# A change to a kernel

A Trainium2 kernel in Tile. Each change is traced through the code before it is run; then its result is given, and at the end why.

## The inputs

From the reference program:

~~~python
D_MODEL = 1024
BATCH = 1
SEQ = 1024
DEPTH = 2
N_A = DEPTH // 2
N_B = DEPTH - N_A
N_VRES = max(N_A - 1, 0)
HEAD_DIM = 64
N_HEADS = D_MODEL // HEAD_DIM
D_FF = 4 * D_MODEL
DECAY_LORA = 64
AAA_LORA = 64
MV_LORA = 32
GATE_LORA = 160
Q_BLOCK = 128
N_MOD = 6
NORM_EPS = 1e-6
GN_EPS = 64e-5
L2_EPS = 1e-12
kernel_name = 'yoco_rwkv7_fox_hybrid'
_drawn_inputs = setup_inputs
def setup_inputs(seed: int = 0) -> dict:
    key = jax.random.key(seed)
    keys = iter(jax.random.split(key, 48))
    f32 = jnp.float32
    def nrm(shape, scale):
        return jax.random.normal(next(keys), shape, f32) * scale
    def unif(shape, lo, hi):
        return jax.random.uniform(next(keys), shape, f32, lo, hi)
    D = D_MODEL
    return {
        'x': nrm((BATCH, SEQ, D), 1.0),
        'c': nrm((BATCH, D), 1.0),
        'mod_w': nrm((DEPTH, D, N_MOD * D), 0.2 * D ** -0.5),
        'mod_b': nrm((DEPTH, N_MOD * D), 0.01),
        'norm_mix_g': 1.0 + nrm((DEPTH, D), 0.02),
        'norm_mlp_g': 1.0 + nrm((DEPTH, D), 0.02),
        'mlp_up': nrm((DEPTH, D, D_FF), D ** -0.5),
        'mlp_down': nrm((DEPTH, D_FF, D), D_FF ** -0.5),
        'rw_mu': unif((N_A, 6, D), 0.0, 1.0),
        'rw_wr': nrm((N_A, D, D), D ** -0.5),
        'rw_wk': nrm((N_A, D, D), D ** -0.5),
        'rw_wv': nrm((N_A, D, D), D ** -0.5),
        'rw_wo': nrm((N_A, D, D), D ** -0.5),
        'rw_w0': unif((N_A, D), -6.0, 0.0),
        'rw_w1': nrm((N_A, D, DECAY_LORA), D ** -0.5),
        'rw_w2': nrm((N_A, DECAY_LORA, D), 0.1 * DECAY_LORA ** -0.5),
        'rw_a0': nrm((N_A, D), 0.1),
        'rw_a1': nrm((N_A, D, AAA_LORA), D ** -0.5),
        'rw_a2': nrm((N_A, AAA_LORA, D), 0.1 * AAA_LORA ** -0.5),
        'rw_g1': nrm((N_A, D, GATE_LORA), D ** -0.5),
        'rw_g2': nrm((N_A, GATE_LORA, D), GATE_LORA ** -0.5),
        'rw_kk': 0.85 + nrm((N_A, D), 0.02),
        'rw_ka': 1.0 + nrm((N_A, D), 0.02),
        'rw_rk': nrm((N_A, N_HEADS, HEAD_DIM), 0.1),
        'rw_lnw': 1.0 + nrm((N_A, D), 0.02),
        'rw_lnb': nrm((N_A, D), 0.01),
        'rw_v0': 1.0 + nrm((N_VRES, D), 0.02),
        'rw_v1': nrm((N_VRES, D, MV_LORA), D ** -0.5),
        'rw_v2': nrm((N_VRES, MV_LORA, D), 0.1 * MV_LORA ** -0.5),
        'kv_norm_g': 1.0 + nrm((D,), 0.02),
        'kv_mod_w': nrm((D, 2 * D), 0.2 * D ** -0.5),
        'kv_mod_b': nrm((2 * D,), 0.01),
        'kv_w': nrm((D, 2 * D + N_HEADS), D ** -0.5),
        'kv_fb': unif((N_HEADS,), 1.0, 5.0),
        'kv_kg': 1.0 + nrm((HEAD_DIM,), 0.02),
        'fx_wqg': nrm((N_B, D, 2 * D), D ** -0.5),
        'fx_qg': 1.0 + nrm((N_B, HEAD_DIM), 0.02),
        'fx_wo': nrm((N_B, D, D), D ** -0.5),
        'final_g': 1.0 + nrm((D,), 0.02),
    }
def setup_inputs(seed=0):
    import zlib
    import numpy as np
    out = dict(_drawn_inputs(seed))
    spreads = {}
    factors = {'norm_mix_g': 2.76,
     'rw_w1': 8.0,
     'rw_w2': 8.0,
     'rw_kk': 4.916,
     'rw_ka': 4.842,
     'rw_lnw': 5.403,
     'rw_lnb': 24.213,
     'kv_norm_g': 8.0,
     'kv_mod_b': 8.0,
     'kv_kg': 8.0,
     'fx_qg': 8.0,
     'final_g': 23.912,
     'norm_mlp_g': 3.259}
    for name, (base, spread) in spreads.items():
        noise = np.random.default_rng([zlib.crc32(name.encode()), seed]).standard_normal(out[name].shape)
        drawn = base * np.exp(spread * noise) if base else spread * noise
        out[name] = __import__('jax').numpy.asarray(drawn.astype(out[name].dtype))
    for name, factor in factors.items():
        out[name] = (out[name] * factor).astype(out[name].dtype)
    return out
~~~

## The kernel

This version passes the check below. Parts that the changes do not touch are left out, as marked.

~~~python
from contextlib import ExitStack
import concourse.bass as bass
import concourse.tile as tile
from concourse import mybir
F32 = mybir.dt.float32
F32R = mybir.dt.float32r
BF16 = mybir.dt.bfloat16
AF = mybir.ActivationFunctionType
ALU = mybir.AluOpType
AX = mybir.AxisListType
PSUM = bass.MemoryType.PSUM
T = 1024
HT = 512
D = 1024
KT = 8
NH = 16
HD = 64
# ... lines 18 to 52 left out
class K:
# ... lines 54 to 67 left out
    def bank(self):
        p, tag, n = self.banks[self.nbank % len(self.banks)]
        self.nbank += 1
        return p.tile([128, HT], F32, name=tag, tag=tag, bufs=n)
    def small(self):
        p, tag, n = self.smalls[self.nsmall % len(self.smalls)]
        self.nsmall += 1
        return p.tile([128, HT], F32, name=tag, tag=tag, bufs=n)
# ... lines 76 to 84 left out
    def mm3(self, ps, wh, wl, hs, k, first, last):
        mm = self.nc.tensor.matmul
        for p, (_, hh, hl) in zip(ps, hs):
            mm(out=p, lhsT=wh, rhs=hh[k], start=first, stop=False)
        for p, (_, hh, hl) in zip(ps, hs):
            mm(out=p, lhsT=wh, rhs=hl[k], start=False, stop=False)
        for p, (_, hh, hl) in zip(ps, hs):
            mm(out=p, lhsT=wl, rhs=hh[k], start=False, stop=last)
# ... lines 93 to 95 left out
    def beside(self, g, other, n):
        due = 0.0
        while True:
# ... lines 99 to 103 left out
            self.take(other, int(due))
            due -= int(due)
    def take(self, g, n):
        for _ in range(n):
            next(g, None)
    def proj(self, hs, src, mts, evac, lead=1):
        mts = list(mts)
        for g in [mts[:lead]] + [[m] for m in mts[lead:]]:
            w = [self.load_w(src(m)) for m in g]
            ps = [[self.bank() for _ in hs] for _ in g]
# ... lines 114 to 124 left out
    def mod(self, src, n0, bcol, out):
        nc = self.nc
        mp, bufs, n = self.mod_pool
        for c in range(0, D, n):
# ... lines 129 to 138 left out
            ps = self.small()
# ... lines 140 to 158 left out
    def rms_g(self, x, out, groups=(3, 7)):
        nc = self.nc
        ps = self.small()
# ... lines 162 to 181 left out
    def pool(self, es, name, bufs=1, side="left", space=None):
        kw = dict(space=space) if space else {}
        return es.enter_context(self.tc.tile_pool(name=name, bufs=bufs, side=side, **kw))
    def run(self, stop=99):
        tc, nc, ap = self.tc, self.nc, self.ap
        V, S = nc.vector, nc.scalar
        with ExitStack() as es:
# ... lines 189 to 200 left out
            V.memset(self.eps64, HD * EPS)
# ... lines 202 to 216 left out
            V.tensor_scalar(out=self.kg8, in0=self.col("kg"), scalar1=HD ** 0.5, scalar2=None, op0=ALU.mult)
            self.md = cp.tile([128, 112], F32, name="md")
            self.A = cp.tile([128, 40], F32, name="A")
            self.G = cp.tile([128, 32], F32, name="G")
# ... lines 221 to 224 left out
            self.Vd = dt("Vd", [T, D])
# ... lines 226 to 230 left out
            self.Ld = dt("Ld", [2 * KT, 128, 8, HD])
# ... lines 232 to 245 left out
            self.zt = zp.tile([128, T], F32, name="zt")
            self.sv = zp.tile([128, KT, HD], F32, name="sv")
# ... lines 248 to 256 left out
            def beside():
# ... lines 258 to 266 left out
                yield from self.proj([hs], wo, range(KT), self.residual(x, self.G[:, 0:8]), lead=2)
# ... lines 268 to 283 left out
            with ExitStack() as e2:
                self.mod_pool = self.pool(e2, "mp"), 2, D
                hs = self.gated(1, hp1)
                self.take(m0, self.ND[0])
                self.drain(self.proj([hs], wo, range(KT), self.residual(x, self.G[:, 0:8]), lead=2))
                m1 = self.mlp(x, 0, (1,), hp1, md)
                self.take(m1, 2)
                self.take(m0, self.ND[1])
                self.drain(m0)
                self.take(m1, 40)
                for j in range(6):
                    self.drain(self.layer_mod(1, j))
                    self.take(m1, 40)
                for j in range(2):
                    self.drain(self.mod(ap["kvmodw"], j * D, PC["kvmodb"] + j * 8, self.md[:, 96 + j * 8:104 + j * 8]))
                    self.take(m1, 40)
                for o, j in ((16, 2), (24, 5)):
                    V.tensor_scalar(out=self.G[:, o:o + 8], in0=self.mdc(1, j), scalar1=1.0, scalar2=None, op0=ALU.add)
                self.gains(self.col("nmix1", 0, 8), self.mdc(1, 1), self.A[:, 16:24])
                self.gains(self.col("nmlp1", 0, 8), self.mdc(1, 4), self.A[:, 24:32])
                self.gains(self.col("kvg", 0, 8), self.md[:, 104:112], self.A[:, 32:40])
                self.take(m1, 100)
                rs = self.rs = [xq.tile([128, HT], F32, name=f"rs{j}") for j in range(2)]
                self.rms(x[0], rs[0])
                kv = self.norm_half(x, 0, rs[0], self.A[:, 32:40], self.md[:, 96:104], hp)
                q0 = self.norm_half(x, 0, rs[0], self.A[:, 16:24], self.mdc(1, 0), hp2)
                self.drain(m1)
            eg.close()
            for n in self.dbg:
                self.tap(n, getattr(self, n))
            if self.tap_x(x, stop, 3):
                ed.close()
                return
            ev = self.pool(e3, "evq", 2, side="right")
            def queries():
                yield from self.query(q0, ev)
                q1 = self.norm_half(x, 1, rs[1], self.A[:, 16:24], self.mdc(1, 0), hp)
                yield from self.query(q1, ev)
            q = queries()
            self.phase_kv(x, rs, kv, hp1, q, ev)
            eh.close()
            ex.close()
            if stop <= 4:
                return
            self.phase_fox(q, pg)
            e3.close()
            self.phase_out(x, hp, pg, es)
    def norm_half(self, x, j, rs, A, sh, hp):
        hh = [hp.tile([128, HT], F32R, name="hh", tag="hh") for k in range(KT)]
# ... lines 333 to 339 stand in the diff
    SG = 2
    EF = 1
    NG8 = 0.8
    UA = 7
    UC = 10
    NMW = 5
    NMA = 7
    KL = 4
    RP = 0
    MK = 0
    KA = 16
    NS0 = 40
    NS = 1.5
    NA = 2.2
    NW = (2, 2)
    NB = 5.4
    NC = 3
    NP = (3, 3, 3)
    PR = 2.2
    NG = 2
    ND = (20, 40)
    GATE = True
    def tap_x(self, x, stop, at):
        if stop == at:
            for j in range(2):
                for k in range(KT):
                    self.nc.sync.dma_start(out=self.ap["out"][k][:, j * HT:(j + 1) * HT], in_=x[j][k])
        return stop == at
    def load_x(self, pool, j):
        x = [pool.tile([128, HT], F32, name=f"x{j}{k}") for k in range(KT)]
        for k in range(KT):
            self.nc.sync.dma_start(out=x[k], in_=self.ap["xT"][k][:, j * HT:(j + 1) * HT])
        return x
    def phase_rwkv(self, es):
        tc, nc, ap = self.tc, self.nc, self.ap
        V, S, G = nc.vector, nc.scalar, nc.gpsimd
        hp1 = self.pool(es, "h1", side="right")
        ev = self.pool(es, "ev", 2, side="right")
        xj = self.pool(es, "xj", 8, side="right")
        al = hp1.tile([64, T], F32, name="al")
        h = [None, [hp1.tile([128, HT + 1], F32, name=f"hb{k}") for k in range(KT)]]
        eh = ExitStack()
        hp0 = self.pool(eh, "h0", side="right")
        lw = [hp0.tile([128, KT, n], F32, name=f"lw{n}{i}") for i, n in enumerate((128, 128, 32))]
        h[0] = [hp0.tile([128, HT + 1], F32, name=f"ha{k}") for k in range(KT)]
        pa = self.pool(eh, "pa", space=PSUM)
        banks, smalls = self.banks, self.smalls
        self.banks = banks * 2 + [(pa, "pk", 3)] * 3
        self.smalls = smalls + [(pa, "pmt", 1)]
        G.memset(self.zt[64:65], 1.0)
        with ExitStack() as ex:
            xp = self.pool(ex, "xin")
            x = [self.load_x(xp, 0), None]
            rs = [xp.tile([128, HT], F32, name=f"rs{j}") for j in range(2)]
            def norm_g(j):
                for k in range(KT):
                    if j == 0:
                        G.memset(h[0][k][:, 0:1], 0.0)
                    else:
                        G.tensor_copy(out=h[1][k][:, 0:1], in_=h[0][k][:, HT:HT + 1])
                    t = self.t()
                    V.scalar_tensor_tensor(out=t, in0=x[j][k], scalar=self.A[:, k:k + 1], in1=rs[j], op0=ALU.mult, op1=ALU.mult)
                    S.activation(out=h[j][k][:, 1:], in_=t, func=AF.Identity, bias=self.mdc(0, 0)[:, k:k + 1])
                    yield
            with ExitStack() as e2:
                self.mod_pool = self.pool(e2, "mp", side="right"), self.NMA, D
                self.rms(x[0], rs[0], range(KT))
                self.drain(self.layer_mod(0, 1))
                self.gains(self.col("nmix0", 0, 8), self.mdc(0, 1), self.A[:, 0:8])
                self.drain(self.layer_mod(0, 0))
            ex.enter_context(tc.issue_after(self.mod_load.ins))
            for t, n in zip(lw, ("wa1", "g1", "g1b")):
                nc.sync.dma_start(out=t, in_=ap[n])
            self.drain(norm_g(0))
            self.mod_pool = self.pool(eh, "mp2", side="right"), self.NMW, D
            def second():
                x[1] = self.load_x(xp, 1)
                yield from self.rms_g(x[1], rs[1])
                yield from norm_g(1)
            k = self.stream(h, 0, 2, xj, ev, al, self.KL)
            self.take(k, self.KA)
            k = self.both(self.lora_wa(h, 0, lw, al), k, 1)
            self.take(k, self.NS0)
            def mods():
                for i in (2, 3, 4, 5):
                    yield from self.layer_mod(0, i)
                V.tensor_scalar(out=self.G[:, 0:8], in0=self.mdc(0, 2), scalar1=1.0, scalar2=None, op0=ALU.add)
                V.tensor_scalar(out=self.G[:, 8:16], in0=self.mdc(0, 5), scalar1=1.0, scalar2=None, op0=ALU.add)
                self.gains(self.col("nmlp0", 0, 8), self.mdc(0, 4), self.A[:, 8:16])
            m = mods()
            if self.MK:
                with tc.issue_after(self.w_load.ins):
                    self.take(m, 2)
            self.beside(second(), k, self.NS)
            for _ in k:
                self.take(m, self.MK)
        r = self.stream(h, 0, 1, xj, ev, al)
        if self.RP:
            with tc.high_priority():
# ... lines 439 to 445 stand in the diff
            self.take(v, self.N0)
            eh.close()
        def dense():
            yield from v
            yield from self.lora_wa(h, 1, self.raw("wa1"), al)
            for i in (1, 2, 0):
                yield from self.stream(h, 1, i, xj, ev, al)
            yield from self.lora_g(h, 1, [0] + self.raw("g1", "g1b"))
        def rest():
            for _ in self.both(self.lora_g(h, 0, lw), r, 3):
                self.take(m, self.NMD)
                yield
            self.drain(m)
        return rest(), done, dense()
    def both(self, a, b, n):
        for _ in a:
            yield
            for _ in range(n):
                if next(b, 0) is None:
                    yield
        yield from b
    def raw(self, *names):
        w = []
        for n in names:
            m = self.ap[n].shape[2]
            w.append(self.wp.tile([128, KT, m], F32, name="wraw", tag="wraw", bufs=self.NW[0]))
            self.nc.sync.dma_start(out=w[-1], in_=self.ap[n])
        return w
    def lora_wa(self, h, j, lw, al):
        nc, S = self.nc, self.nc.scalar
        s = slice(j * HT, (j + 1) * HT)
        ps = self.bank()
        for k in range(KT):
            xx = self.shift(h[j][k])
            for i, o in ((1, 0), (4, 64)):
                nc.tensor.matmul(out=ps[o:o + 64], lhsT=lw[0][:, k, o:o + 64], rhs=self.mix(h[j][k], xx, i, k), start=k == 0, stop=k == KT - 1)
                yield
        S.activation(out=self.zt[0:64, s], in_=ps[0:64], func=AF.Tanh)
        S.copy(out=al[:, s], in_=ps[64:128])
    def lora_g(self, h, j, lw):
        nc, S = self.nc, self.nc.scalar
        s = slice(j * HT, (j + 1) * HT)
        ps = [self.bank() for _ in range(2)]
        for k in range(KT):
            xg = self.mix(h[j][k], self.shift(h[j][k]), 5, k)
            for p, w in ((ps[0], lw[1]), (ps[1][96:128], lw[2])):
                nc.tensor.matmul(out=p, lhsT=w[:, k], rhs=xg, start=k == 0, stop=k == KT - 1)
                yield
        g = self.t()
        for a, p in ((g, ps[0]), (self.zt[96:128, s], ps[1][96:128])):
# ... lines 496 to 498 left out
    def stream(self, h, half, which, xj, ev, al, lead=2):
        nc, ap = self.nc, self.ap
        V, S, PE = nc.vector, nc.scalar, nc.tensor
        ident = self.cst("ident")
        j = half
        s = slice(j * HT, (j + 1) * HT)
        def e(n, b=2):
            return ev.tile([128, HT], F32, name=n, tag=n, bufs=b)
        def evac_v(m, j, ps):
# ... lines 508 to 510 left out
            pt = self.small()
            for i in range(4):
                PE.transpose(out=pt[:, i * 128:(i + 1) * 128], in_=v[:, i * 128:(i + 1) * 128], identity=ident)
            ptv = pt.rearrange("p (g c) -> p g c", c=HD)
            mean = ev.tile([128, 8], F32, name="vm", tag="vm")
            V.tensor_reduce(out=mean, in_=ptv, axis=AX.X, op=ALU.add)
            V.tensor_scalar(out=mean, in0=mean, scalar1=1.0 / HD, scalar2=None, op0=ALU.mult)
            vc = e("e1").rearrange("p (g c) -> p g c", c=HD)
            V.tensor_tensor(out=vc, in0=ptv, in1=mean[:, :, None].broadcast_to([128, 8, HD]), op=ALU.subtract)
            nc.sync.dma_start(
                out=self.Vd.rearrange("(a p) d -> p a d", p=128)[:, j * 4:(j + 1) * 4, m * 128:(m + 1) * 128],
# ... lines 522 to 526 left out
        st = []
        def evac_k(m, j, ps):
            kr, kk = e("e0"), e("e1")
            S.copy(out=kr, in_=ps)
            S.activation(out=kk, in_=kr, func=AF.Square, scale=self.col("kk", m))
            pn = self.small()
            PE.matmul(out=pn, lhsT=self.cst("blk"), rhs=kk, start=True, stop=True)
            V.tensor_scalar(out=kk, in0=pn, scalar1=1e-24, scalar2=None, op0=ALU.max)
            st.append((m, kr, kk))
            if len(st) < 2:
                return
            for m, kr, kk in st:
                S.activation(out=kk, in_=kk, func=AF.Ln)
            for m, kr, kk in st:
                S.activation(out=kk, in_=kk, func=AF.Exp, scale=-0.5)
            for m, kr, kk in st:
                a2, at, kp = ev.tile([64, 128], F32, name="a2", tag="a2"), e("e2", 1), e("e3", 1)
                nc.sync.dma_start(out=a2, in_=ap["a2"][m])
                pa = self.small()
                PE.matmul(out=pa, lhsT=a2, rhs=al[:, s], start=True, stop=True)
                S.activation(out=at, in_=pa, func=AF.Tanh, scale=0.5, bias=self.a0h[:, m:m + 1])
                V.scalar_tensor_tensor(out=kk, in0=kr, scalar=self.col("kk", m), in1=kk, op0=ALU.mult, op1=ALU.mult)
                S.activation(out=kp, in_=at, func=AF.Identity, scale=self.kah[:, m:m + 1], bias=self.ka1[:, m:m + 1])
                V.tensor_tensor(out=kp, in0=kp, in1=kr, op=ALU.mult)
                V.scalar_tensor_tensor(out=at, in0=at, scalar=1.0, in1=kk, op0=ALU.add, op1=ALU.mult)
                for dst, src in ((self.kkd, kk), (self.kpd, kp), (self.bd, at)):
                    nc.sync.dma_start(out=dst[m][:, s], in_=src)
            st.clear()
        mu, w, evac = ((3, "wv", evac_v), (0, "wr", evac_r), (2, "wk", evac_k))[which]
        hh, hl = [], []
        for k in range(KT):
            x = self.mix(h[j][k], self.shift(h[j][k]), mu, k)
            a = xj.tile([128, HT], F32R, name="xh", tag="xh")
            b = xj.tile([128, HT], F32R, name="xl", tag="xl")
            self.split(a, b, x)
            hh.append(a)
            hl.append(b)
        yield from self.proj([(j, hh, hl)], lambda m: ap[w][m], range(KT), evac, lead=lead)
    def shift(self, h):
        xx = self.t()
        self.nc.gpsimd.tensor_tensor(out=xx, in0=h[:, 0:HT], in1=h[:, 1:HT + 1], op=ALU.subtract)
        return xx
    def mix(self, h, xx, j, k):
        o = self.t()
        self.nc.vector.scalar_tensor_tensor(out=o, in0=xx, scalar=self.col("mu", j * 8 + k), in1=h[:, 1:HT + 1], op0=ALU.mult, op1=ALU.add)
        return o
    def phase_wkv(self, es, rest, done):
        tc, nc, ap = self.tc, self.nc, self.ap
# ... lines 575 to 587 stand in the diff
        def erl(n, shape, bufs=2):
            return wa.tile(shape, F32, name=n, tag=n, bufs=bufs)
        def bank(n, bufs=1):
            return (self.pe if n == "pe" else pool["p"]).tile([128, 512], F32, name=n, tag=n, bufs=bufs)
        P = erl("P", [128, C, HD + 1], 1)
        V.memset(P[:, :, 0:1], 1.0)
        mask = self.cst("mask")[:, None, :]
        c3 = lambda a: a.rearrange("p (c t) -> p c t", t=HD)
        def each(lhs, rhs, rows=64, r0=0, o0=0, n=64, ps=None):
            ps = ps if ps is not None else bank("pl", 2)
            for c in range(C):
                for e in range(2):
                    b, o = e * 64 + r0, e * 64 + o0
                    PE.matmul(out=ps[o:o + rows, c * n:(c + 1) * n], lhsT=lhs(b, c), rhs=rhs(b, c), start=True, stop=True)
                if c == 3 and n == 64:
                    yield
            yield
# ... lines 605 to 620 stand in the diff
            for c in range(C):
                V.tensor_tensor_scan(out=Pi[:, c * HD:(c + 1) * HD], data0=self.cst("ones", HD), data1=sg[:, c * HD:(c + 1) * HD], initial=0.0, op0=ALU.mult, op1=ALU.add)
            S.activation(out=P[:, :, 1:], in_=c3(Pi), func=AF.Exp, scale=-DECAY)
            S.activation(out=Pi, in_=Pi, func=AF.Exp, scale=DECAY)
            pc = erl("pc", [128, C], 3)
            G.tensor_copy(out=pc, in_=P[:, :, HD])
            V.scalar_tensor_tensor(out=bk[:, 0], in0=bk[:, 0], scalar=0.5, in1=c3(Pi), op0=ALU.mult, op1=ALU.mult)
            V.scalar_tensor_tensor(out=ar[:, 0], in0=ar[:, 0], scalar=-1.0, in1=P[:, :, 0:64], op0=ALU.mult, op1=ALU.mult)
            lb = erl("lb", [128, C, HD])
            ps = yield from each(lambda b, c: bk[b:b + 64, 0, c], lambda b, c: ar[b:b + 64, 0, c], ps=bank("pe"))
# ... lines 631 to 638 stand in the diff
            lblk = erl("lblk", [32, 32, 32], 1)
            for h in range(2):
                for b in range(2):
                    q = (h * 2 + b) * C
                    nc.sync.dma_start(out=lblk[q:q + C], in_=self.Ld[u, h * 64 + b * 32:h * 64 + (b + 1) * 32, :, b * 32:(b + 1) * 32].rearrange("s c t -> c s t"))
            ti = erl("ti", [32, 2, 32, 32], 1)
            tm = [erl(f"tm{i}", [32, 256], 1) for i in range(2)]
            tT = ti[:, 1]
            G.memset(tT, 0.0)
            G.memset(tT.rearrange("p a b -> p (a b)")[:, 0:1024:33], 1.0)
            for s in range(31):
                n = 31 - s
                for E, t, a, b in ((V, tm[0], 0, min(s + 1, self.SC)), (G, tm[1], self.SC, s + 1)):
                    if b > a:
                        t3 = t[:, :n * (b - a)].rearrange("p (a b) -> p a b", b=n)
                        E.tensor_tensor(out=t3, in0=lblk[:, s:s + 1, s + 1:].broadcast_to([32, b - a, n]), in1=tT[:, a:b, s:s + 1].broadcast_to([32, b - a, n]), op=ALU.mult)
                        E.tensor_tensor(out=tT[:, a:b, s + 1:], in0=tT[:, a:b, s + 1:], in1=t3, op=ALU.add)
            S.copy(out=ti[:, 0], in_=tT.rearrange("p a b -> p b a"))
            nc.sync.dma_start(out=self.T32d[u].rearrange("i q f -> q i f"), in_=ti.rearrange("p i a b -> p i (a b)"))
            w.update(ar=ar, bk=bk, lb=lb, pc=pc, kr=kr)
        def late(u, w):
            j, p, ts = where(u)
            ar, bk, lb = w["ar"], w["bk"], w["lb"]
            tt, ta = lng("tt", [128, C, HD]), lng("ta", [128, C, 32], 1)
            for h in range(2):
                for b in range(2):
                    q, r = (h * 2 + b) * C, slice(h * 64 + b * 32, h * 64 + (b + 1) * 32)
                    nc.sync.dma_start(out=tt[r, :, b * 32:(b + 1) * 32], in_=self.T32d[u, 1, q:q + C].rearrange("c (a b) -> a c b", b=32))
                    if b == 0:
                        nc.sync.dma_start(out=ta[r], in_=self.T32d[u, 0, q:q + C].rearrange("c (a b) -> a c b", b=32))
# ... lines 669 to 677 stand in the diff
                for i in range(4):
                    for e in range(2):
                        PE.matmul(out=ps[H[e], i * 128:(i + 1) * 128], lhsT=bk[H[e], 1, q * 4 + i], rhs=ar[H[e], :, q * 4 + i], start=True, stop=True)
                yield
                V.tensor_tensor(out=lm[:, q * 4:(q + 1) * 4].rearrange("p c i t -> p c (i t)"), in0=ps.rearrange("p (c t) -> p c t", t=128),
                                in1=mask.broadcast_to([128, 4, 128]), op=ALU.mult)
            x2 = lng("x2", [128, C, 32], 1)
            ps = yield from each(lambda b, c: lb[b:b + 32, c, 32:64], lambda b, c: ta[b:b + 32, c], rows=32, o0=32, n=32)
            for e in range(2):
                r = slice(e * 64 + 32, e * 64 + 64)
                S.copy(out=x2[r], in_=ps[r])
            ps = yield from each(lambda b, c: bk[b:b + 64, 0, c], lambda b, c: ar[b:b + 64, 1, c])
            V.tensor_tensor(out=mb, in0=ps, in1=mask[:, :, 64:].broadcast_to([128, C, HD]), op=ALU.mult)
            ps = yield from each(lambda b, c: x2[b:b + 32, c], lambda b, c: tt[b:b + 32, c, 32:64], rows=32, r0=32, n=32)
            for e in range(2):
                r = slice(e * 64, e * 64 + 32)
                S.copy(out=tt[r, :, 32:64], in_=ps[r])
            bv = lng("bv", [128, W], 1)
            nc.sync.dma_start(out=two(bv), in_=pair(self.VTd, p, ts))
            ps = bank("pl", 2)
            PE.matmul(out=ps, lhsT=self.cst("blk"), rhs=w["kr"], start=True, stop=True)
            yield
            V.tensor_tensor(out=bv, in0=ps, in1=bv, op=ALU.mult)
            nc.sync.dma_start(out=pair(self.bvd, p, ts), in_=two(bv))
            bt, kt = lng("bt", [128, C, HD]), lng("kt", [128, C, HD])
            for i, dst in ((0, bt), (1, kt)):
                ps = bank("pl", 2)
                for c in range(4):
                    PE.transpose(out=ps[:, c * 128:(c + 1) * 128], in_=bk[:, i, 2 * c:2 * c + 2].rearrange("p c t -> p (c t)"), identity=ident)
                yield
                ps = ps.rearrange("p (c e d) -> p e c d", e=2, d=HD)
                for e in range(2):
                    d = dst[H[e]].rearrange("p (c h) d -> p h c d", h=2)
                    for h, copy in ((0, S.copy), (1, V.tensor_copy)):
                        copy(out=d[:, h], in_=ps[H[h], e])
            w.update(v=v, lm=lm, mb=mb, bt=bt, kt=kt, tt=tt)
        def chain(u, w):
# ... lines 715 to 728 stand in the diff
                    ins = PE.matmul(out=ps[H[e]], lhsT=lhs[H[e]], rhs=rhs[H[e]], start=start, stop=stop)
# ... lines 730 to 766 stand in the diff
                    both(y, v[:, i], lm[:, i, 1], first, False)
                    ins = both(y, us[:, q], mb[:, i], False, True)
                yield ins, ins2
            w["y"] = y = lng("y", [128, W], 1)
            S.copy(out=y, in_=yp)
        gate_a = {}
        self.ngated = 0
        def gate(u, w):
            j, p, ts = where(u)
            y, bv, rs = w["y"], self.t(), self.t()
            if u % 8 == 0:
                gate_a[j] = lng("ga", [128, W], 1)
                nc.sync.dma_start(out=gate_a[j], in_=self.gad[:, j * HT:(j + 1) * HT])
            ga = gate_a[j][:, ts.start - j * HT:ts.stop - j * HT]
            nc.sync.dma_start(out=two(bv), in_=pair(self.bvd, p, ts))
            S.activation(out=rs, in_=y, func=AF.Square)
            ps = self.small()
            PE.matmul(out=ps, lhsT=self.cst("blk"), rhs=rs, start=True, stop=True)
            yield
# ... lines 786 to 800 stand in the diff
            self.ngated += 1
        ws = [{} for _ in range(2 * KT)]
        def step(gens):
            for _ in range(self.NR):
                for g in gens:
                    g[2] += g[1] / self.NR
                    while g[2] >= 1:
                        g[2] -= 1
                        next(g[0], None)
        def units(beside):
            for u in range(2):
                self.beside(early(u, ws[u]), rest, self.NP[u])
            self.drain(rest)
            done()
            pool.update(s=self.pool(es, "wkv", 2), p=self.pool(es, "pm", space=PSUM))
            self.beside(late(0, ws[0]), beside, self.NP[2])
            last = iter(())
            for u in range(2 * KT):
                def prep():
                    if self.EF and u + 2 < 2 * KT:
                        yield from early(u + 2, ws[u + 2])
                    if u + 1 < 2 * KT:
                        yield from late(u + 1, ws[u + 1])
                    if not self.EF and u + 2 < 2 * KT:
                        yield from early(u + 2, ws[u + 2])
                pg = prep()
                gens = [[pg, self.PR, 0.0], [last, self.NG8 if u == 8 else self.NG, 0.0], [beside, self.NA if u < self.UA else self.NC if u < self.UC else self.NB, 0.0]]
                ch = chain(u, ws[u])
                while True:
                    with tc.high_priority():
                        ins = next(ch, None)
                    if ins is None:
                        break
                    with ExitStack() as ea:
                        for i in ins:
                            if i is not None and self.GATE:
                                ea.enter_context(tc.issue_after(i.ins))
                        step(gens)
                self.drain(pg)
                self.drain(last)
                last = gate(u, ws[u])
            self.drain(last)
        return units
    def gated(self, j, hp):
        hh, hl = [], []
        for k in range(KT):
            t = self.t()
            self.nc.sync.dma_start(out=t, in_=self.yd[k][:, j * HT:(j + 1) * HT])
# ... lines 849 to 856 left out
    def out_fox(self, x, j, hp):
# ... lines 858 to 864 left out
        yield from self.proj([(j, hh, hl)], lambda m: self.ap["fwo"][m], range(KT), self.residual(x, self.G[:, 16:24]))
    def mlp(self, x, l, js, hp, md):
# ... lines 867 to 872 left out
        gain = self.G[:, 8 + 16 * l:16 + 16 * l]
# ... lines 874 to 882 left out
        def down(c):
            ms = [[(j, [mid[c * 2 + k, j][0] for k in range(2)], [mid[c * 2 + k, j][1] for k in range(2)]) for j in js]][0]
            evac = self.residual(x, gain)
            for q in range(2):
                wh, wl = self.load_w(ap["down"][l][c * 2 + q], (128, 2, 4, 128))
                for i in range(4):
                    ps = [self.bank() for _ in js]
# ... lines 890 to 899 left out
    def evac_norm(self, ev, dst, gain, n):
        nc = self.nc
        V, S, PE = nc.vector, nc.scalar, nc.tensor
        st = []
        def f(m, j, ps):
            sq = ev.tile([128, HT], F32, name="sq", tag="sq", bufs=3)
            S.activation(out=sq, in_=ps, func=AF.Square)
            pn = self.small()
            PE.matmul(out=pn, lhsT=self.cst("blk"), rhs=sq, start=True, stop=True)
            st.append((m, j, ps, pn, ev.tile([128, HT], F32, name="rn", tag="rn", bufs=3), sq))
            if len(st) < n:
                return
            for m, j, ps, pn, rn, sq in st:
                S.activation(out=rn, in_=pn, func=AF.Ln, bias=self.eps64)
            for m, j, ps, pn, rn, sq in st:
                S.activation(out=rn, in_=rn, func=AF.Exp, scale=-0.5)
            for m, j, ps, pn, rn, sq in st:
# ... lines 917 to 922 left out
            st.clear()
# ... lines 924 to 935 left out
    def phase_kv(self, x, rs, kv, hp1, q, ev):
        tc, nc, ap = self.tc, self.nc, self.ap
        V, S, PE = nc.vector, nc.scalar, nc.tensor
        ident = self.cst("ident")
        with ExitStack() as es:
            fp = self.pool(es, "fgate", 1)
            self.rms(x[1], rs[1])
            self.take(q, self.NK)
# ... lines 944 to 946 left out
            def evac(m, j, ps):
# ... lines 948 to 952 left out
                pt = self.small()
                for i in range(4):
                    PE.transpose(out=pt[:, i * 128:(i + 1) * 128], in_=v[:, i * 128:(i + 1) * 128], identity=ident)
                pt = pt.rearrange("p (a e d) -> p a e d", e=2, d=HD)
                for e2, n in ((0, "qh"), (1, "ql")):
                    o = er(n).rearrange("p (a i d) -> p a i d", i=2, d=HD)
# ... lines 959 to 964 left out
            self.take(g, 16 * self.LK + 8)
            wf, wfl = self.load_w(ap["wf"], (128, KT, NH))
            ps = [self.bank() for _ in range(2)]
# ... lines 968 to 977 left out
            self.take(g, 16)
            pt = self.small()
            for i in range(8):
                PE.transpose(out=pt[:, i * NH:(i + 1) * NH], in_=fx[:, i * 128:(i + 1) * 128], identity=ident[0:NH, 0:NH])
# ... lines 982 to 984 left out
            self.take(g, 8)
            pc = self.small()
            PE.matmul(out=pc[:, 0:128], lhsT=self.cst("tri"), rhs=lf2, start=True, stop=True)
            PE.matmul(out=pc[:, 128:256], lhsT=self.cst("ones"), rhs=lf2, start=True, stop=True)
            tot = fp.tile([128, 9, NH], F32, name="tot", tag="tot", bufs=1)
            V.memset(tot[:, 0], 0.0)
            V.tensor_copy(out=tot[:, 1:], in_=pc[:, 128:256].rearrange("p (a h) -> p a h", h=NH))
# ... lines 992 to 994 left out
            V.tensor_tensor(out=F, in0=pc[:, 0:128], in1=tot[:, 0:8].rearrange("p a h -> p (a h)"), op=ALU.add)
# ... lines 996 to 1000 left out
            for i in range(2):
                for j in range(2):
                    self.take(g, 8)
                    fr = er("qh")
                    pt = self.small()
                    for a in range(4):
                        t = j * 4 + a
                        PE.transpose(out=pt[0:NH, a * 128:(a + 1) * 128], in_=nf[:, i, t * NH:(t + 1) * NH], identity=ident)
# ... lines 1009 to 1011 left out
    def phase_fox(self, q, pg):
        with ExitStack() as ea:
# ... lines 1014 to 1017 left out
            self.take(q, self.NF0)
            self.beside(self.attend(0, wp, psa), q, self.NQ)
            self.drain(q)
    def phase_out(self, x, hp, pg, es):
        with ExitStack() as em:
            md = self.pool(em, "mid1", 3, side="right")
            def first():
                yield from self.out_fox(x, 0, hp)
                yield from self.mlp(x, 1, (0,), hp, md)
            m0 = first()
# ... lines 1028 to 1036 left out
            self.take(m0, self.NF)
            self.drain(self.out_fox(x, 1, hp1))
            m1 = self.mlp(x, 1, (1,), hp1, md1)
            self.take(m1, 2)
            self.drain(m0)
        self.take(m1, 100)
# ... lines 1043 to 1052 left out
    def attend(self, half, wp, psa):
        tc, nc = self.tc, self.nc
        V, S, G, PE = nc.vector, nc.scalar, nc.gpsimd, nc.tensor
# ... lines 1056 to 1058 left out
        hq = slice(s0, s0 + HT)
        def load(h):
            p, e = divmod(h, 2)
            rows = slice(e * 64, (e + 1) * 64)
# ... lines 1063 to 1067 left out
            G.memset(qa[64:66].bitcast(F32), 1.0)
# ... lines 1069 to 1076 left out
        def scores(ops, t, l, Ps):
            kh, qs, ka, qa, va = ops
            j, b = divmod(t, 2)
            w = (half * 4 + t + 1) * 128
            q = slice(t * 128, (t + 1) * 128)
# ... lines 1082 to 1086 left out
            for i in range(ns):
                o = psa.tile([128, 512], F32, name="ps", tag="ps", bufs=2)
                ps.append(o)
                PE.matmul(out=o[:, 0:r], lhsT=qs[:, q], rhs=kh[:, i * n:i * n + r], start=True, stop=False)
                PE.matmul(out=o[:, 0:r], lhsT=qa[:, q], rhs=ka[:, i * n:i * n + r], start=False, stop=i < ns - 1)
                if i == ns - 1:
                    PE.matmul(out=o[:, n - 128:n], lhsT=self.identb, rhs=self.maskqk, start=False, stop=True)
# ... lines 1094 to 1097 left out
            if b == 0:
                G.memset(P[:, w:], 0.0)
# ... lines 1100 to 1105 left out
        def values(ops, j, Ps, o, e, then):
# ... lines 1107 to 1109 left out
            def products(k, th, tl):
                for i in range(2):
                    c = slice(i * 256, (i + 1) * 256)
                    PE.matmul(out=po, lhsT=va[:, k + i], rhs=th[:, c], start=k + i == 0, stop=False)
                    PE.matmul(out=po, lhsT=va[:, k + i], rhs=tl[:, c], start=False, stop=k + i == n - 1)
                if k + 2 < n:
                    return
                main, low = slice(e * 64, (e + 1) * 64), slice((1 - e) * 64, (2 - e) * 64)
                s = slice(j * 256, (j + 1) * 256)
# ... lines 1119 to 1122 left out
            for k in range(0, n, 2):
                pt = psa.tile([128, 512], F32, name="pt", tag="pt", bufs=2)
                for i in range(2):
                    for b in range(2):
                        PE.transpose(out=pt[:, i * 256 + b * 128:i * 256 + (b + 1) * 128], in_=Ps[b][:, (k + i) * 128:(k + i + 1) * 128], identity=ident)
# ... lines 1128 to 1134 left out
        def finish(h, l, o):
            p, e = divmod(h, 2)
# ... lines 1137 to 1140 left out
            ps = self.small()
            PE.transpose(out=ps[0:4, 0:128], in_=r1, identity=ident)
# ... lines 1143 to 1150 left out
            for u in range(2):
                nc.sync.dma_start(out=rb[u * 64:(u + 1) * 64], in_=self.rd[h - 1 + u:h + u, hq].broadcast_to([64, HT]))
            G.tensor_tensor(out=rb, in0=rb, in1=g, op=ALU.mult)
            G.tensor_tensor(out=o, in0=o, in1=rb, op=ALU.mult)
# ... lines 1155 to 1190 left out
def layout(inputs):
# ... lines 1192 to 1218 left out
    return {
# ... lines 1220 to 1226 left out
        "w2": split8(np.concatenate([g["rw_w2"][0], g["rw_w0"]], 0)),
        "a2": split8(g["rw_a2"][0]), "g2": split8(g["rw_g2"][0]),
# ... lines 1229 to 1250 left out
~~~

## The check

Each version is built for the chip and then run in the instruction-level simulator with its race detector on. The run must end, and the outputs must be finite and agree with the reference within bounds. A version can fail by a data race, a semaphore race, a deadlock, NaN or inf, wrong values, a read of memory that it has not written, or a refusal by the build. The simulator fills memory that was never written with NaN and refuses most reads of bytes that still belong to an earlier tile. Tile gives a tile its slot at its first write; tiles of one tag take their slots in the order in which the code first writes them, while other ready work may be reordered; a deadlock over slots is found when the kernel is built.

## Change 1, to the kernel above

~~~diff
--- before.py
+++ after.py
@@ -333,7 +333,9 @@
         hl = [hp.tile([128, HT], F32R, name="hl", tag="hl") for k in range(KT)]
         self.normed(x[j], rs, A, sh, hh, hl)
         return j, hh, hl
-    N0 = 17
+    N0 = 33
+    QP = 4
+    R0 = 33
     NR = 4
     SC = 10
     NMD = 1
@@ -439,7 +441,7 @@
                 self.take(r, 1)
             self.take(r, 16)
         else:
-            self.take(r, 17)
+            self.take(r, self.R0)
         v = self.stream(h, 0, 0, xj, ev, al)
         def done():
             self.banks, self.smalls = banks, smalls
@@ -575,13 +577,16 @@
         V, S, G, PE = nc.vector, nc.scalar, nc.gpsimd, nc.tensor
         ident = self.cst("ident")
         H = (slice(0, 64), slice(64, 128))
+        QP, CP = self.QP, 8 // self.QP
         C = 8
         W = C * HD
+        TU = CP * HD
+        UP = HT // TU
         def where(u):
-            j, g, q = u // 8, u % 8 // 2, u % 2
-            return j, 2 * g, slice(j * HT + q * 256, j * HT + (q + 1) * 256)
-        two = lambda a: a.rearrange("p (q t) -> p q t", q=2)
-        pair = lambda d, p, ts: d[p:p + 2, :, ts].rearrange("q p t -> p q t")
+            j, g, q = u // 8, u % 8 // UP, u % UP
+            return j, QP * g, slice(j * HT + q * TU, j * HT + (q + 1) * TU)
+        two = lambda a: a.rearrange("p (q t) -> p q t", q=QP)
+        pair = lambda d, p, ts: d[p:p + QP, :, ts].rearrange("q p t -> p q t")
         wa, pool = self.pool(es, "wkva", 2), {}
         def lng(n, shape, bufs=2):
             return pool["s"].tile(shape, F32, name=n, tag=n, bufs=bufs)
@@ -605,16 +610,16 @@
             return ps[:, 0:C * n].rearrange("p (c t) -> p c t", t=n)
         def early(u, w):
             j, p, ts = where(u)
-            w2 = erl("w2", [65, 2, 128], 1)
-            nc.sync.dma_start(out=w2, in_=ap["w2"][p:p + 2].rearrange("q k n -> k q n"))
+            w2 = erl("w2", [65, QP, 128], 1)
+            nc.sync.dma_start(out=w2, in_=ap["w2"][p:p + QP].rearrange("q k n -> k q n"))
             ar = erl("ar", [128, 2, C, HD], 3)
             bk = erl("bk", [128, 2, C, HD])
             for dst, src in ((ar[:, 0], self.kkd), (bk[:, 0], self.bd), (bk[:, 1], self.kpd), (ar[:, 1], self.Rd)):
                 nc.sync.dma_start(out=two(dst.rearrange("p c t -> p (c t)")), in_=pair(src, p, ts))
             sg, Pi = erl("sg", [128, W], self.SG), erl("Pi", [128, W], 1)
             ps = bank("pe")
-            for q in range(2):
-                PE.matmul(out=ps[:, q * 256:(q + 1) * 256], lhsT=w2[:, q], rhs=self.zt[0:65, ts], start=True, stop=True)
+            for q in range(QP):
+                PE.matmul(out=ps[:, q * TU:(q + 1) * TU], lhsT=w2[:, q], rhs=self.zt[0:65, ts], start=True, stop=True)
             yield
             S.activation(out=sg, in_=ps, func=AF.Tanh, scale=0.5)
             G.tensor_scalar(out=sg, in0=sg, scalar1=0.5, scalar2=0.5, op0=ALU.mult, op1=ALU.add)
@@ -631,8 +636,8 @@
             V.tensor_tensor(out=lb, in0=ps, in1=mask[:, :, 0:64].broadcast_to([128, C, HD]), op=ALU.mult)
             nc.sync.dma_start(out=self.Ld[u], in_=lb)
             kr = erl("sg", [128, W], self.SG)
-            for i in range(2):
-                q = slice(i * 4, i * 4 + 4)
+            for i in range(QP):
+                q = slice(i * CP, (i + 1) * CP)
                 V.scalar_tensor_tensor(out=c3(kr)[:, q], in0=bk[:, 1, q], scalar=self.col("rk", p + i), in1=ar[:, 1, q], op0=ALU.mult, op1=ALU.mult)
             G.tensor_tensor(out=bk[:, 1], in0=bk[:, 1], in1=c3(Pi), op=ALU.mult)
             G.tensor_tensor(out=ar[:, 1], in0=ar[:, 1], in1=P[:, :, 1:], op=ALU.mult)
@@ -669,9 +674,9 @@
                     else:
                         G.memset(tt[r, :, 0:32], 0.0)
             v = lng("v", [128, C, HD])
-            for i in range(4):
-                q, e = divmod(i, 2)
-                nc.sync.dma_start(out=v[H[e], q * 4:(q + 1) * 4], in_=self.Vd[ts, (p + q) * 128 + e * 64:(p + q) * 128 + (e + 1) * 64].rearrange("(c s) d -> s c d", s=64))
+            for e in range(2):
+                for c in range(CP):
+                    nc.sync.dma_start(out=v[H[e]].rearrange("p (q c) d -> p c q d", c=CP)[:, c], in_=self.Vd[ts.start + c * 64:ts.start + (c + 1) * 64, p * 128:(p + QP) * 128].rearrange("s (q e d) -> s e q d", e=2, d=HD)[:, e])
             lm, mb = lng("lm", [128, C, 2, HD]), lng("mb", [128, C, HD])
             for q in range(2):
                 ps = bank("pl", 2)
@@ -715,14 +720,14 @@
             j, p, ts = where(u)
             ar, v, lm, mb, bt, kt, tt, pc = (w[n] for n in ("ar", "v", "lm", "mb", "bt", "kt", "tt", "pc"))
             yp = bank("py")
-            old = self.sv[:, p:p + 2]
+            old = self.sv[:, p:p + QP]
             begin, end = ts.start == 0, ts.stop == T
-            pc = pc.rearrange("p (q c) -> p q c", q=2)
+            pc = pc.rearrange("p (q c) -> p q c", q=QP)
             def small(n, bufs=2):
-                return lng(n, [128, 2, HD], bufs)
+                return lng(n, [128, QP, HD], bufs)
             def scaled(st, c):
                 sp = small("sp")
-                G.tensor_tensor(out=sp, in0=st, in1=pc[:, :, c:c + 1].broadcast_to([128, 2, HD]), op=ALU.mult)
+                G.tensor_tensor(out=sp, in0=st, in1=pc[:, :, c:c + 1].broadcast_to([128, QP, HD]), op=ALU.mult)
                 return sp
             def both(ps, lhs, rhs, start, stop):
                 for e in range(2):
@@ -730,37 +735,37 @@
                 return ins
             st = None if begin else old
             sp = None if begin else scaled(old, 0)
-            for c in range(4):
-                first, last = begin and c == 0, end and c == 3
-                ps = bank("pq")[:, 0:128].rearrange("p (q d) -> p q d", q=2)
-                for q in range(2):
-                    i = q * 4 + c
+            for c in range(CP):
+                first, last = begin and c == 0, end and c == CP - 1
+                ps = bank("pq")[:, 0:QP * HD].rearrange("p (q d) -> p q d", q=QP)
+                for q in range(QP):
+                    i = q * CP + c
                     ins = both(ps[:, q], lm[:, i, 0], v[:, i], True, first)
                     if not first:
                         ins = both(ps[:, q], ar[:, 0, i], st[:, q], False, True)
-                xs = small("xs")
+                xs = small("xs", 1)
                 yield ins, S.copy(out=xs, in_=ps)
-                ps = bank("pq")[:, 0:128].rearrange("p (q d) -> p q d", q=2)
-                for q in range(2):
-                    ins = both(ps[:, q], tt[:, q * 4 + c], xs[:, q], True, True)
+                ps = bank("pq")[:, 0:QP * HD].rearrange("p (q d) -> p q d", q=QP)
+                for q in range(QP):
+                    ins = both(ps[:, q], tt[:, q * CP + c], xs[:, q], True, True)
                 us = small("us")
                 yield ins, V.tensor_copy(out=us, in_=ps)
                 prev, ins2 = st, None
                 if not last:
-                    ps = bank("pq")[:, 0:128].rearrange("p (q d) -> p q d", q=2)
-                    st = small("st", 3) if c < 3 else old
-                    for q in range(2):
-                        i = q * 4 + c
+                    ps = bank("pq")[:, 0:QP * HD].rearrange("p (q d) -> p q d", q=QP)
+                    st = small("st", 3) if c < CP - 1 else old
+                    for q in range(QP):
+                        i = q * CP + c
                         both(ps[:, q], kt[:, i], v[:, i], True, False)
                         both(ps[:, q], bt[:, i], us[:, q], False, True)
                         if first:
                             ins2 = V.tensor_scalar(out=st[:, q], in0=ps[:, q], scalar1=pc[:, q, c:c + 1], scalar2=None, op0=ALU.mult)
                         else:
                             ins2 = V.scalar_tensor_tensor(out=st[:, q], in0=ps[:, q], scalar=pc[:, q, c:c + 1], in1=sp[:, q], op0=ALU.mult, op1=ALU.add)
-                    if c < 3:
+                    if c < CP - 1:
                         sp = scaled(st, c + 1)
-                for q in range(2):
-                    i = q * 4 + c
+                for q in range(QP):
+                    i = q * CP + c
                     y = yp[:, i * HD:(i + 1) * HD]
                     if not first:
                         both(y, prev[:, q], ar[:, 1, i], True, False)
@@ -786,15 +791,15 @@
             S.activation(out=rs, in_=ps, func=AF.Ln, scale=1.0 / HD, bias=self.gneps)
             S.activation(out=rs, in_=rs, func=AF.Exp, scale=-0.5)
             ps = self.small()
-            for q in range(2):
-                c = slice(q * 256, (q + 1) * 256)
-                g2 = lng("g2", [128, 2, 128], 1)
-                nc.sync.dma_start(out=g2[:, 0], in_=ap["g2"][p + q][0:128])
-                nc.sync.dma_start(out=g2[96:128, 1], in_=ap["g2"][p + q][128:160])
+            g2 = lng("g2", [128, 2, QP, 128], 1)
+            nc.sync.dma_start(out=g2[:, 0], in_=ap["g2"][p:p + QP, 0:128].rearrange("q k n -> k q n"))
+            nc.sync.dma_start(out=g2[96:128, 1], in_=ap["g2"][p:p + QP, 128:160].rearrange("q k n -> k q n"))
+            for q in range(QP):
+                c = slice(q * TU, (q + 1) * TU)
                 V.scalar_tensor_tensor(out=y[:, c], in0=y[:, c], scalar=self.col("lnw", p + q), in1=rs[:, c], op0=ALU.mult, op1=ALU.mult)
                 V.scalar_tensor_tensor(out=y[:, c], in0=y[:, c], scalar=self.col("lnb", p + q), in1=bv[:, c], op0=ALU.add, op1=ALU.add)
-                PE.matmul(out=ps[:, c], lhsT=g2[:, 0], rhs=ga, start=True, stop=False)
-                PE.matmul(out=ps[:, c], lhsT=g2[96:128, 1], rhs=self.zt[96:128, ts], start=False, stop=True)
+                PE.matmul(out=ps[:, c], lhsT=g2[:, 0, q], rhs=ga, start=True, stop=False)
+                PE.matmul(out=ps[:, c], lhsT=g2[96:128, 1, q], rhs=self.zt[96:128, ts], start=False, stop=True)
                 yield
             V.tensor_tensor(out=y, in0=y, in1=ps, op=ALU.mult)
             nc.sync.dma_start(out=pair(self.yd, p, ts), in_=two(y))
~~~

### Trace

1. The hunks in order.
 - Constants: `N0` goes from 17 to 33, with new `QP = 4` and `R0 = 33`. `NA`, `NC`, `NB`, `NP`, `UA`, `UC` stay.
 - `self.take(r, self.R0)`: how far the `wr` stream is traced before the wkv phase.
 - `where`, `two`, `pair`: a unit is now 4 head pairs by 128 columns.
 - `early`: `w2` is `[65, 4, 128]`, four matmuls into `pe`; the `kr` loop runs over four pairs.
 - `late`: the `v` loads from `Vd`.
 - `chain`: `sv[:, p:p+4]`, `small` tiles `[128, 4, 64]`, `xs` with one buffer, `pq` views of 256 columns, loop `range(CP)`.
 - `gate`: one `g2` tile `[128, 2, 4, 128]`.

2. Index map. `CP = 2`, `TU = 128`, `UP = 4`. u=0 gives j=0, p=0, columns 0:128; u=3 gives p=0, 384:512; u=4 gives p=4, 0:128; u=8 gives j=1, p=0, 512:640; u=15 gives p=4, 896:1024. Every (pair, column) is covered once. `begin` holds for u=0 and 4, `end` for u=11 and 15. The state in `sv[:, 0:4]` passes u=3 to u=8, and `sv[:, 4:8]` passes u=7 to u=12, so time order per pair is kept.

3. Shapes. `two(bv)` is `[128, 4, 128]` and `pair` gives p, q, t of the same size. Column block i = q*2 + c holds pair q, chunk c, and `lm[:, i]`, `v[:, i]`, `tt[:, q*CP+c]`, `pc[:, q, c]` all follow it. The new `v` DMA has destination `[64, 4, 64]` (p, q, d) and source s, q, d from 64 rows and 512 columns of `Vd`; equal shapes, partitions in dim 0.

4. PSUM. `pq` uses 4*64 = 256 fp32, 1 KiB of a 2 KiB bank. For each q the start and the closing matmul are adjacent before the next q starts, so the bit clearing over a whole bank per quadrant, which the Trainium skill's PSUM page describes, never falls between a start and its own add. In `gate` each q likewise opens and closes its own 128 columns. This closes.

5. `xs` with one buffer. At c=1, `S.copy(out=xs)` needs the c=0 slot; its readers are the `tt` matmuls of c=0, issued before the `us` copy. They do not depend on c=1, so the slot frees. No cycle.

6. Space. `w2` grows 1 KiB, `sp` and `us` 1 KiB each, `st` 1.5 KiB, `xs` none, `g2` 3 KiB: 7.5 KiB per partition. The pool totals are in left-out lines, so no sum can be formed.

7. `g2` writers: rows 0:128 of index 0 and rows 96:128 of index 1 are loaded for all four q before the loop. The matmuls read exactly those. Closed.

8. First units: are `Rd`, `kkd`, `Vd` for pairs 0 to 3 written before `early(0)` and `late(0)` read them? `proj`'s inner lines are left out; the constants 17 and 33 fit 8 yields per output tile, with two led tiles using 16 and their evacuation at the 17th `next`. Tiles 2 and 3 then evacuate at the 25th and 33rd. `take(r, 33)` and `take(v, 33)` cover m=0..3, and the k stream is exhausted. This closes.

9. Half 0, pairs 4 to 7: `rest` is drained before `late(0)`, so `Rd` is complete. `Vd` m=4..7 is first needed by `late(4)`, traced in `prep` of u=3; that takes 32 more `next` calls on the v stream. `late(0)` yields 2 + 1 + 2 + 1 + 1 + 2 = 9 times, each worth `NP[2] = 3`, so about 27 calls, and units 0 to 2 add more. This closes.

10. Half 1: who writes `kkd`, `kpd`, `bd` at columns 512:640, and when relative to `early(8)`? The writer is `dense()`: rest of v, `lora_wa(h, 1, ...)`, then streams 1, 2, 0. `early(8)` comes from `prep` of u=6, and `EF = 1` places `yield from early(u + 2, ws[u + 2])` first. Its DMAs are traced at the first `next(pg)`.

11. Calls needed before `early(8)`: 31 yields left of v, 16 of `lora_wa`, 64 of `wr`, then `evac_k`, which writes DRAM in pairs and so stores m=2,3 at the 33rd call of `wk`. Total 31 + 16 + 64 + 33 = 144. In the old version: 47 + 16 + 64 + 17 = 144 too.

12. Calls made. In the unit loop `beside` advances only in `step(gens)`, once per yield of `chain`, at `NA = 2.2` for u < 7. The chain yields three times per c: after `xs`, after `us`, and `yield ins, ins2`. Formerly 4*3 = 12 yields, 26.4 calls a unit; now `range(CP)` gives 2*3 = 6 yields, 13.2 calls a unit.

13. Old: 27 + 6*26.4 = 185 by the start of u=6, above 144. For `late(8)` the old need is 47 + 16 + 64 + 64 + 17 = 208 against 27 + 7*26.4 = 211, so the rate fits this count closely. New: 27 + 6*13.2 = 106 by the start of u=6. At call 106 `dense()` has spent 31 + 16 and is 59 calls into `wr`; `wk` of half 1 has not begun.

14. Does anything else advance `beside`? `self.drain(pg)` and `self.drain(last)` move only prep and gate. The head of the generator passed as `beside` is in left-out lines; extra work there could only delay `dense`, unless `dense` was advanced elsewhere, which no printed line shows.

15. Consequence. `early(8)` issues `nc.sync.dma_start(out=two(...), in_=pair(src, p, ts))` from `kkd`, `bd`, `kpd` at columns nobody has written in program order. Tile orders dependencies as traced, so the later stores only wait for this read. The bytes are NaN.

16. Nearby places share it: `late(8)` needs `Vd` of half 1, with 27 + 7*13.2 = 119 calls made by the start of u=7. `gate(8)`, which reads `gad` of half 1, also comes before `lora_g(h, 1, ...)`.

17. Weighing. Shapes, banks and state order close. Space is open but unproved. The halved number of chain steps against unchanged rates puts the half-1 reads before their writes in the trace, on every schedule. The forecast is that NaN from unwritten DRAM surfaces during the run; the same event could be reported as a read of unwritten memory.

Verdict before the run: it produces NaN or inf (chance of passing: 10 in 100).

### Result

The version produced NaN or inf.

~~~text
NonfiniteError: kkd_92 has 65536 nan elements, 100%
~~~

## Trying a fix

Steps 12 to 15 found it: 65536 is 4 pairs × 128 partitions × 128 columns, one whole `kkd` read, likely `early(8)`'s. Per-step rates `NA`, `NC`, `NB` must double for six chain steps. `NG8` slips likewise: 0.8 × 6 cannot give gate(7) its six calls.

~~~diff
--- before.py
+++ after.py
@@ -342,5 +342,5 @@
     SG = 2
     EF = 1
-    NG8 = 0.8
+    NG8 = 6
     UA = 7
     UC = 10
@@ -353,8 +353,8 @@
     NS0 = 40
     NS = 1.5
-    NA = 2.2
+    NA = 4.4
     NW = (2, 2)
-    NB = 5.4
-    NC = 3
+    NB = 10.8
+    NC = 6
     NP = (3, 3, 3)
     PR = 2.2
~~~

With whole calls, about 27 + 6·26 = 183 precede u=6 against 144 needed, and 209 precede u=7 against 208 for `Vd`. `gad` needs about 256, with 281 made before gate(8). Gate(7) ends in the first step of u=8, at about call 251, before `dense` ends and `yd` can be read. The margin of one call, the left-out consumer and a new slot order remain risks; those counts make passing likely. Chance of passing: 77 in 100.

The patched version passed the check.

The run confirms that the doubled rates cure the unwritten read and keep four pairs a unit; no hunk was tested alone, and no chip ran the patched version. The `NG8` hunk is a guess at a left-out `yd` reader, and gives up gate(7)'s spread over u=8. The "margin of one call" is wider, since `early(9)` is traced before `late(8)`.

## Why change 1 failed

The rule that decides is that Tile takes dependencies as traced, so a read traced before its store gets the earlier bytes. Before the change, 12 `chain` yields a unit at `NA = 2.2` carried `dense()` past the half-1 stores in time. A chip would be harmed (not run): it would read whatever DRAM held and compute with it.

The trace in hindsight. The forecast was right, and steps 10 to 13 decided it. The 100% figure agrees with step 13's remark that `wk` of half 1 "has not begun": by step 8's count the first two pairs are stored only at that stream's 17th call. Step 8's 8 yields per output tile and step 9's 27 calls rest on left-out lines; the results agree with both. Nothing in the head of the generator passed as `beside`, step 14's doubt, advanced `dense` far enough. Steps 12, 13 and 16 keep fractions of a call that never add up across units, because `gens` is made anew with 0.0 in each unit: 12 old chain steps give 26 whole calls and 6 new ones 13, so the counts of 185, 211, 106 and 119 should be 183, 209, 105 and 118, which changes no conclusion. Step 6's space doubt is settled, since the build went through. For step 16's further reads, the patched version has about 27 + 7 × 26 = 209 calls by the start of u=7, against 208 for `late(8)`, and the calls made while `early(9)` is traced come on top. By u=9 it has about 281, above the 256 or so that `gad` needs.

To carry over. When a change alters how many times a generator yields, recount every producer advanced a fixed number of calls per yield, and check that its stores are still traced before the first read of those bytes.
